# A change to a kernel

A Trainium2 kernel in raw Bass. Each change is traced through the code before it is run; then its result is given, and at the end why.

## The inputs

From the reference program:

~~~python
D_MODEL = 1024
BATCH = 1
SEQ = 512
DEPTH = 2
N_MEM = 256
HEAD_DIM = 64
MIX_WIDTH = 3 * D_MODEL // 4
MIX_HEADS = MIX_WIDTH // HEAD_DIM
MEM_HEADS = 4
MEM_WIDTH = MEM_HEADS * HEAD_DIM
NSA_KV_GROUPS = 4
NSA_GROUP_SIZE = MIX_HEADS // NSA_KV_GROUPS
KV_WIDTH = NSA_KV_GROUPS * HEAD_DIM
CMP_BLOCK = 32
CMP_STRIDE = 16
CMP_HIDDEN = 2 * HEAD_DIM
SEL_BLOCK = 64
SEL_TOPN = 16
WINDOW = 512
NSA_Q_BLOCK = 64
FORCE_SCORE = 1.0e4
NSA_IN = MIX_WIDTH + 6 * KV_WIDTH + 3 * MIX_HEADS + MEM_WIDTH
DECAY_LORA = 64
ICLR_LORA = 64
GATE_LORA = 160
RW_SHIFT = 3 * MIX_WIDTH + DECAY_LORA + ICLR_LORA + GATE_LORA
RW_IN = RW_SHIFT + MEM_WIDTH
GN_EPS = 64e-5
FFN_HIDDEN = -(-8 * D_MODEL // (3 * 256)) * 256
N_NSA = (DEPTH + 1) // 2
N_RWKV = DEPTH // 2
RMS_EPS = 1e-6
NEG_INF = -1e30
DEPTH_2 = 1
MEM_LEN = 256
D_MIX = D_MODEL
SSD_DIM = D_MIX // 2
SSD_HEAD_DIM = 64
SSD_HEADS = SSD_DIM // SSD_HEAD_DIM
SSD_GROUPS = 2
SSD_STATE = 64
CONV_K = 4
CHUNK = 128
SB_HEAD_DIM = 64
def setup_inputs(seed=0):
    out = dict(first_inputs(seed))
    for name, value in second_inputs(seed + 1).items():
        if name != "x":
            out[name + "_2"] = value
    return out
def setup_inputs(seed=0):
    import zlib
    import numpy as np
    out = dict(_drawn_inputs(seed))
    spreads = {}
    factors = {'norm_mem': 7.57,
     'rw_w2': 8.0,
     'rw_k_k': 2.924,
     'rw_lnx_b': 5.107,
     'norm_mix_g_2': 2.809,
     'conv_b_2': 4.397,
     'ssd_norm_g_2': 6.049,
     'sb_norm_g_2': 5.12,
     'norm_xa_g_2': 8.0,
     'norm_mem_g_2': 8.0,
     'norm_ff_g_2': 10.319,
     'final_g_2': 8.081}
    for name, (base, spread) in spreads.items():
        noise = np.random.default_rng([zlib.crc32(name.encode()), seed]).standard_normal(out[name].shape)
        drawn = base * np.exp(spread * noise) if base else spread * noise
        out[name] = __import__('jax').numpy.asarray(drawn.astype(out[name].dtype))
    for name, factor in factors.items():
        out[name] = (out[name] * factor).astype(out[name].dtype)
    return out
~~~

## The kernel

This version passes the check below. Parts that the changes do not touch are left out, as marked.

~~~python
import math
from contextlib import ExitStack
import numpy as np
import concourse.bass as bass
from concourse import mybir
F32 = mybir.dt.float32
F16 = mybir.dt.float16
BF16 = mybir.dt.bfloat16
ALU = mybir.AluOpType
ACT = mybir.ActivationFunctionType
AX = mybir.AxisListType
P = 128
D = 1024
KC = D // P
S = 512
# ... lines 16 to 66 left out
        self.n, self.bank, self.eng, self.order = n, n % NBANK, eng, order
        self.split = None
def block_stack(nc, a, out, upto=None):
    ctx = ExitStack()
    with ctx:
# ... lines 72 to 82 left out
        arena = sb("arena", [P, 54 * S])
# ... lines 84 to 87 left out
        blockones = sb("blockones", [P, P])
# ... lines 89 to 116 left out
        bank = [banks[:, i, :] for i in range(8)]
# ... lines 118 to 127 left out
        acc_full = sem("acc_full")
        evac_v = sem("evac_v")
# ... lines 130 to 173 left out
        chain_v = sem("chain_v")
# ... lines 175 to 200 left out
        rp_exp = sem("rp_exp")
# ... lines 202 to 204 left out
        rp_rk = sem("rp_rk")
# ... lines 206 to 298 left out
        vrow("rw_r_k", a["rw_r_k"].rearrange("l (c two) d -> (l c) (two d)", two=2), 6)
# ... lines 300 to 314 left out
        def col(name, j, p0=0, p1=P):
            return cols[p0:p1, vec[name] + j:vec[name] + j + 1]
# ... lines 317 to 340 left out
        dgain = lambda dn, k: col(dn["gain"][0], dn["gain"][1] + k)
# ... lines 342 to 465 left out
                    dd = dist[:, (TT - 1 - i) * P:S]
                    g0 = (1 + kind) * H1 + heads[0]
                    group((20, 22, 24, 6), (40, 42, 48), N=N, gates=[gates[:, i, g0 + 3 * w:g0 + 3 * w + 1] for w in range(2)],
                          first=([(ob[s_, :], vcb[:, h // R1, :], PTc[0:NCMP, h, :]) for h, s_ in zip(heads, sides)]
                                 if i == QORDER[0] and kind == 0 else None),
                          units=[dict(q=[x[s_, c, i * P:i * P + P] for x in qT], k=[x[s_, c // 3, 0:N] for x in kT_], D=dd,
                                      o=ob[s_, i * P:i * P + P], start=False, slope=slopes[h],
                                      v=[v_[:, t, h // R1 * HD:h // R1 * HD + HD] for t in range(i + 1)])
                                 for h, s_ in zip(heads, sides)],
                          evac=(ob, c) if (i == QORDER[-1] and kind == 1) else None, ob=(i == QORDER[0] and kind == 0),
                          copy_v=(kind == 1))
        def mem_groups(l, qm, pb, ptb, out_banks):
            for c in range(2):
                ob = out_banks[c]
                for i in range(TT):
                    group(pb, ptb, N=M, gates=None, first=None, ob=(i == 0), copy_v=False,
                          units=[dict(slope=1.0, q=qm[hf * HD:hf * HD + HD, c, i * P:i * P + P], k=kmT[l][hf * HD:hf * HD + HD, c, :],
                                      D=zeros[:, :], o=ob[hf * HD:hf * HD + HD, i * P:i * P + P], start=True,
                                      v=[vm[l][:, t, (2 * c + hf) * HD:(2 * c + hf + 1) * HD] for t in range(2)])
                                 for hf in range(2)],
                          evac=(ob, 6 + c) if i == TT - 1 else None)
        mem_groups(0, qmT, (20, 22, 24, 6), (40, 42, 48), bank[6:8])
        att_stage["nsa"].append(len(groups))
        def residual(w_dram, h, k):
            jobs = []
            per_panel = PANEL // k
            for c0 in range(0, D, per_panel):
                w = columns(w_dram, c0, per_panel, k)
                for c in range(per_panel // P):
                    t, mm, v = feature_tile(w, c * P, P, h, "v", k=k)
                    jobs.append((t, mm, (c0 // P) + c, v))
            return jobs
        def residual_half(w_dram, h, k, hf):
            ts = [tile("v") for _ in range(4)]
            ps = []
            for k0 in range(0, k, 4):
                kk = min(4, k - k0)
                w = columns(w_dram[k0 * P:(k0 + kk) * P, :], hf * 512, 512, kk)
                ps.append((w, k0, kk))
            return hf, ts, ps, h
        wo_jobs = [None, []]
        wo_jobs[0] = []
        wo0 = a["w_o"][0]
        for b in range(4):
            cs = slice(b * M, b * M + M)
            w = split_panel(KC, M, *[
                ((lambda s, gp=gp, e=e: s.rearrange("p (k n) -> p k n", k=KC)[sides[e], 3 * gp:3 * gp + 3, :]),
                 wo0[(6 * gp + 3 * e) * HD:(6 * gp + 3 * e + 3) * HD, cs].rearrange("(r d) n -> d r n", d=HD))
                for gp in range(2) for e in range(2)],
                ((lambda s: s.rearrange("p (k n) -> p k n", k=KC)[:, 6:8, :]),
                 wo0[MIX:MIX + M, cs].rearrange("(k p) n -> p k n", p=P)))
            for c in range(2):
                t, mm, v = feature_tile(w, c * P, P, hT, "v")
                wo_jobs[0].append((t, mm, 2 * b + c, v))
        hid = parts(0, 32)
        hraw = [blk(32, 2), blk(34, 2)]
        def swiglu(l):
            nm = deferred(xT, hF, ("norm2", l * KC), [acc_a], rows=rsb[:, :])
            jobs = []
            wi = a["w_ffn_in"][l]
            for b in range(FT):
                w = split_panel(KC, 2 * P, *[
                    ((lambda s, o=o: s.rearrange("p (k n) -> p k n", k=KC)[:, :, o * P:o * P + P]),
                     wi[:, o * FH + b * P:o * FH + b * P + P].rearrange("(k p) n -> p k n", p=P)) for o in range(2)])
                jobs.append((feature_tile(w, 0, P, hF, "v"), feature_tile(w, P, P, hF, "v"), b))
            return [nm, jobs, [], l * FT]
        ffn = [swiglu(0)]
        ffn[0][2] = [residual_half(a["w_ffn_out"][0], hid, FT, hf) for hf in range(2)]
        rT, kT7, vT7 = blk(0, 6), blk(6, 6), blk(12, 6)
        kkT, bT, bonT = blk(18, 6), blk(24, 6), blk(30, 6)
        lo, lo2, lo3, qm1 = blk(36)[:, 0, :], blk(37)[:, 0, :], blk(38)[:, 0, :], blk(39, 2)
        n1b = deferred(xT, hT, ("norm1", KC), [acc_a], rows=rsb[:, :])
        ffn[0].append(n1b)
        tzr = ntmp
        wr = a["rw_w_in"][0]
        rw_jobs = []
        def rw_panel(b):
            return columns(wr, b * M, M)
        def shift_job(w, c, j, m=P):
            dst = blk(j)[:, 0, :] if j < 18 else (lo, lo2, lo3)[j - 18][0:m, :]
# ... lines 546 to 553 stand in the diff
                rp_tiles[i - LORA0].update(w=tile("a"), a=tile("a"), g=tile("a"))
            for j in range(JP):
                if RP0[j] + 1 == i:
                    rp_tiles[j]["n"] = tile("v")
            for j in range(JP):
                if BON0[j] == i:
                    rp_tiles[j]["b"] = tile("v")
        w = rw_panel(9)
        for c in range(2):
            shift_job(w, c, 18 + c)
        w = columns(wr, 2560, 32)
        shift_job(w, 0, 20, 32)
        w = columns(wr, 2592, M)
        for c in range(2):
# ... lines 568 to 574 stand in the diff
                rw_tiles(len(rw_jobs) - 1)
        rw_tiles(len(rw_jobs))
        shift_n = {j: n for n, j in enumerate(x[4] for x in rw_jobs if x[4] is not None)}
        lw = blk(14, 3)[:, :, :].rearrange("p a w -> p (a w)")
        lw2 = blk(10, 2)[0:32, :, :].rearrange("p a w -> p (a w)")[:, 0:MIX]
        lora_dmas = [(lw[0:64, 0:MIX], a["rw_w2"][0]), (lw[64:128, 0:MIX], a["rw_a2"][0]),
                     (lw[:, MIX:2 * MIX], a["rw_g2"][0, 0:P, :]), (lw2, a["rw_g2"][0, P:160, :])]
        att_stage["mem1"] = [len(groups)]
        mem_groups(1, qm1, (18, 20, 22, 30), (24, 26, 28), [bank[7], bank[7]])
        att_stage["mem1"].append(len(groups))
        mem1 = groups[att_stage["mem1"][0]:]
        for i, g in enumerate(mem1):
            g["s"] = [bank[4][:, 0:M], bank[5][:, 0:M]]
            g["P"] = [blk((4, 5, 21)[i % 3])[:, 0, w * M:w * M + M] for w in range(2)]
            g["PTs"] = blk(22 + i % 2)[:, 0, :]
            g["PT"] = [g["PTs"][:, w * M:w * M + M] for w in range(2)]
        gT = blk(48, 6)
        second = [t_[:, 0:6, :].rearrange("p k s -> p (k s)").bitcast(F32) for t_ in (h_hi, h_lo)]
        tmp = [[blk(i)[:, 0, :] for i in ((41, 42, 43, 44, 45) if j % 2 == 0 else (36, 37, 38, *((16, 17) if j == 1 else (46, 47))))]
               for j in range(JP)]
        pc = sb("pc", [P, JP, NCH])
        mix = [arena[:, b * S:(b + JP) * S].bitcast(dt).rearrange("p (k w) -> p k w", k=JP)[:, :, 0:S]
               for b, dt in ((6, F16), (12, BF16))]
        chunk = lambda v, d: v[:, :, d * CH:d * CH + CH]
        jn = lambda v: v.rearrange("p (j n) -> p j n", j=JP)
        o_ = 36 * S
        own = [arena[:, o_ + i * 384:o_ + (i + 1) * 384] for i in range(11)]
        GA = [jn(arena[:, o_:o_ + 768]), jn(second[0][:, 0:768])]
        GK = [jn(arena[:, o_ + 768:o_ + 1536]), jn(second[0][:, 768:1536])]
        BT, KT, VT, TTf = ([jn(own[4 + i]), jn(second[1][:, i * 384:i * 384 + 384])] for i in range(4))
        Ym, Xm, Um = (jn(own[8 + i]) for i in range(3))
        o_ += 11 * 384
        T2 = arena[:, o_:o_ + 768].rearrange("p (h w n) -> p h w n", h=2, w=2)
        o_ += 768
        NALT = 3
        ALT = arena[:, o_:o_ + NALT * 384].rearrange("p (a n) -> p a n", a=NALT)
        state = sb("state", [P, JP, HD])
        EARLY = NBANK
        wo_jobs[1], wo_early = [], []
        of_mix = lambda p_, k: mix[p_][:, k, :] if k < JP else hT[p_][:, k, :]
        for c0 in range(0, D, M):
            w = columns(a["w_o"][1], c0, M)
            for c in range(M // P):
                t = tile("v")
                v = bank[t.bank][:]
                until_tile(w, t)
                prods = lambda ks: [(w[a_][:, k, c * P:c * P + P], of_mix(b_, k), w, k) for k in ks
                                    for a_, b_ in (("hi", 0), ("hi", 1), ("lo", 0))]
                if len(wo_early) < EARLY:
                    wo_early.append((t, v, prods((6, 7))))
                    wo_jobs[1].append((t, [(v, prods(range(JP)))], c0 // P + c, v))
                else:
                    wo_jobs[1].append((t, [(v, prods(range(KC)))], c0 // P + c, v))
        ffn.append(swiglu(1))
        r1row = blk(51)[:, 0, :]
        mem2_panel = rows_panel(a["mem_2"], 2)
        memT2, mn2 = blk(40, KC, M), parts(36, KC, M)
        rsbm2 = blk(49)[:, 0, M:2 * M]
        mem2_tiles = [tile("va"[k % 2]) for k in range(KC // 2)]
        until_tile(mem2_panel, mem2_tiles[-1])
        ffn[1][2].append(residual_half(a["w_ffn_out"][1], hid, FT, 0))
        mem2_norm = deferred(memT2, mn2, ("norm_mem_g_2", 0), [blk(49)[:, 0, 0:M]], n=M, eps_col=1, rows=rsbm2, colr=rcol[:, 8:10])
        kxT, vx = blk(44, 4, M), blk(46, 2)
        mem2_jobs = []
        for b in range(2):
            w = columns(a["w_xk_2"][0], b * M, M)
            for c in range(2):
                t, mm, v = feature_tile(w, c * P, P, mn2, "v", n=M)
                mem2_jobs.append((t, mm, kxT[:, 2 * b + c, :], v, None))
        for b in range(2):
            w = columns(a["w_xv_2"][0], b * M, M)
            t, mm, v = token_tile(w, 0, M, mn2, range(2), "va"[b % 2])
            mem2_jobs.append((t, mm, vx[:, :, b * M:b * M + M], v, range(2)))
        ffn[1][2].append(residual_half(a["w_ffn_out"][1], hid, FT, 1))
        n1f = deferred(xT, hT, ("norm_mix_g_2", 0), [acc_a, acc_b], rows=r1row, colr=rcol[:, 0:TT], gains=("final_norm", 0))
        ffn[1].append(n1f)
        tz2 = blk(24, 2)
        zT, xbc, q2, k2, v2 = blk(0, 4), blk(4, 6), blk(10, 4), blk(14, 4), blk(18, 4)
        wi2 = a["w_in_2"][0]
        z_jobs, conv_jobs, qkv_jobs = [], [], []
# ... lines 655 to 790 left out
        def _(pool):
# ... lines 792 to 828 left out
            link(ms(blockones[:], 0.0))
            for hf in range(2):
                s_ = slice(hf * HD, hf * HD + HD)
                link(ms(blockones[s_, s_], 1.0))
# ... lines 833 to 934 left out
        def _(pe):
# ... lines 936 to 947 left out
            def products(t, sums, nm=None):
                opened(t)
                for v, prods in sums:
                    for i, p in enumerate(prods):
                        if p[2] is not None:
                            arrived(p[2])
                        if nm is not None and (nm["j"], p[3]) not in seen:
                            seen.add((nm["j"], p[3]))
                            if p[3] < nm["k"]:
                                pe.wait_ge(nm["sem"], nm["c"] + p[3] + 1)
                        last = mm(v, p[0], p[1], start=(i == 0), stop=(i == len(prods) - 1))
                last.then_inc(acc_full, 1)
# ... lines 960 to 974 left out
            def gemm(jobs, nm=None, sums=None, at=0, then={}):
                for n, j in enumerate(jobs):
                    products(j[0], j[1], nm)
# ... lines 978 to 1108 left out
                last.then_inc(cmp_s, 1)
            def cmp_turned(xs):
                pe.wait_ge(cmp_w, 1)
                for x in xs:
                    if x >= 4:
                        pe.wait_ge((cmp_pt, cmp_ptv)[x % 2], (x - 4) // 2 + 1)
                    for i in range(TT):
                        last = nc.tensor.transpose(bank[4 + x % 4][0:NCMP, i * P:i * P + P], CU[:, i * H1 + x, :], ident[:])
                    last.then_inc(cmp_t, 1)
            gemm([gate_job])
            gemm(nsa_rest, then={1: cmp_scores, 6: lambda: cmp_turned(cmp_turns[0]),
                                 7: lambda: cmp_turned(cmp_turns[1]), 8: lambda: cmp_turned(cmp_turns[2])})
            if upto == "nsa":
                return
            read_out(pe, jobs_of(nsa_jobs))
            pe.wait_ge(qk_lo, sum(isinstance(j[2], list) for j in nsa_jobs))
            pe.wait_ge(consts, 2)
            pe.wait_ge(cmp_pt, 6)
            pe.wait_ge(cmp_ptv, 6)
            attention("nsa")
            pe.wait_ge(att_out, groups[att_stage["nsa"][1] - 1]["out0"] + 1)
            gemm(wo_jobs[0])
            def swiglu_pe(f):
                nm, jobs, halves, h0, then = f
                for g_, u_, j in jobs:
                    products(g_[0], g_[1], nm)
                    if j == 0:
                        row_sums(nm)
                    products(u_[0], u_[1])
                if f is ffn[1]:
                    arrived(mem2_panel)
                    for k, t in enumerate(mem2_tiles):
                        turned(t, [(bank[t.bank][:, (2 * kk + tt) * P:(2 * kk + tt) * P + P],
                                    mem2_panel["v"][:, tt, (2 * k + kk) * P:(2 * k + kk) * P + P])
                                   for kk in range(2) for tt in range(2)])
                split_sum(halves, h0)
            if upto == "wo0":
                return
            swiglu_pe(ffn[0])
            if upto == "l0":
                return
            def lora(j):
                if j == 0:
                    pe.wait_ge(lora_in, 2)
                    pe.wait_ge(lora_w, 16 * len(lora_dmas))
                t, s_ = rp_tiles[j], slice(j * P, j * P + P)
                b_ = lambda n: bank[t[n].bank][:]
                products(t["w"], [(b_("w"), [(lw[0:64, s_], lo[0:64, :], None)])])
                products(t["a"], [(b_("a"), [(lw[64:128, s_], lo[64:128, :], None)])])
                products(t["g"], [(b_("g"), [(lw[:, MIX + j * P:MIX + j * P + P], lo2, None),
                                             (lw2[:, j * P:j * P + P], lo3[0:32, :], None)])])
            def mem_scores(g):
                n = g["n"]
                if g is mem1[0]:
                    pe.wait_ge(evac_v, max(x[0].order for x in rw_jobs if x[4] is None) + 1)
                pe.wait_ge(att_exp, n)
                scored([(g["s"][w], u["q"], u["k"]) for w, u in enumerate(g["units"])]).then_inc(att_scores, 1)
            def mem_turn(g):
                n = g["n"]
                pe.wait_ge(att_weight, n + 1)
                pe.wait_ge(att_weight_p, n + 1)
                pe.wait_ge(att_copied, n)
                for w in range(2):
                    for t in range(2):
                        last = nc.tensor.transpose(bank[6][:, w * M + t * P:w * M + t * P + P], g["P"][w][:, t * P:t * P + P], ident[:])
                last.then_inc(att_turned, 1)
            def mem_values(g):
                n = g["n"]
                pe.wait_ge(att_copied, n + 1)
                if g is mem1[4]:
                    pe.wait_ge(mem_out, 1)
                for t in range(2):
                    for w, u in enumerate(g["units"]):
                        last = mm(u["o"], u["v"][t], g["PT"][w][:, t * P:t * P + P], start=(t == 0), stop=(t == 1),
                                  skip_group_check=True)
                last.then_inc(att_pv, 1)
            def rp_norm(j):
                t = rp_tiles[j]["n"]
                pe.wait_ge(rp_square, j + 1)
                products(t, [(bank[t.bank][:], [(blockones[:], tmp[j][1], None)])])
            def rp_bonus(j):
                t = rp_tiles[j]["b"]
                pe.wait_ge(rp_rk, j + 1)
                products(t, [(bank[t.bank][:], [(blockones[:], tmp[j][2], None)])])
            def rw_pieces(i):
                if 0 <= i - LORA0 < JP:
                    lora(i - LORA0)
                k = i - ATT0
                if 0 <= k < 8:
                    mem_scores(mem1[k])
                if 0 <= k - 2 < 8:
                    mem_turn(mem1[k - 2])
                if 0 <= k - 3 < 8:
                    mem_values(mem1[k - 3])
                for j in range(JP):
                    if RP0[j] + 1 == i:
                        rp_norm(j)
                for j in range(JP):
                    if BON0[j] == i:
                        rp_bonus(j)
            gemm(rw_jobs, n1b, n1b, then={i: lambda i=i: rw_pieces(i) for i in range(len(rw_jobs))})
            rw_pieces(len(rw_jobs))
            if upto == "rp":
                return
            read_out(pe, [rp_tiles[-1]["b"]])
            pe.wait_ge(rp_done, JP)
            halves2 = [slice(0, HD), slice(HD, P)]
            def small_mm(out_bank, lf, rf, pairs=range(JP), j0=0, c0=0):
                for j in pairs:
                    for hs in halves2:
                        o = c0 + (j - j0) * HD
                        last = mm(out_bank[hs, o:o + HD], lf(hs, j), rf(hs, j), start=True, stop=True)
                return last
            AR = arena[:, 0:24 * S].rearrange("p (w j t) -> p w j t", w=4, j=6)
            half = [range(0, 3), range(3, 6)]
            Tg = lambda w_: (lambda hs, j: T2[hs, j // 3, w_, j % 3 * HD:j % 3 * HD + HD])
            def gram(c, name, src, b0):
                for j in range(JP):
                    for hs in halves2:
                        o = bank[b0 + j // 3][hs, (j % 3) * P:(j % 3) * P + P]
                        cs = slice(c * CH, c * CH + CH)
                        last = mm(o.rearrange("p (w t) -> p w t", w=2), src[hs, j, cs], AR[hs, 0:4:3, j, cs], start=True, stop=True)
                last.then_inc(rc_t, 1)
            def tok(c, src, b_, turn=lambda hs: ident[hs, hs]):
                cs = slice(c * CH, c * CH + CH)
                small_mm(b_, lambda hs, j: src[hs, j, cs], lambda hs, j: turn(hs)).then_inc(rc_t, 1)
            def gn_squared(d):
                pe.wait_ge(gn_square, d + 1)
                mm(jn(bank[7][:, 0:384]), blockones[:], chunk(kkT, d), start=True, stop=True).then_inc(gn_sum, 1)
            def wo_mem(early):
                for t, v, prods in early:
                    opened(t)
                    for i, p in enumerate(prods):
                        arrived(p[2])
                        mm(v, p[0], p[1], start=(i == 0), stop=False, skip_group_check=True)
            for c in range(NCH + 1):
                prep, d = c < NCH, c - 1
                e = d % 2
                ds = slice(d * CH, d * CH + CH)
                if d >= 0:
                    pe.wait_ge(rc_a, RC_A.at("tokv", d))
                    if d:
                        pe.wait_ge(rs_v, RS_V.at("s", d - 1))
                    for j in range(JP):
                        for hs in halves2:
                            o = bank[6][hs, j * HD:j * HD + HD]
                            mm(o, GK[e][hs, j, HD:P], VT[e][hs, j, :], start=True, stop=False)
                            last = mm(o, kkT[hs, j, ds], state[hs, j, :], start=False, stop=True)
                    last.then_inc(rs_t, 1)
                if prep:
                    gram(c, "ga", bT, 0)
                if d >= 0:
                    pe.wait_ge(rs_v, RS_V.at("x", d))
                    pe.wait_ge(rc_v, RC_V.at("t51b", d))
                    if d:
                        pe.wait_ge(gn_root, d)
                    small_mm(bank[7], lambda hs, j: TTf[e][hs, j, :], lambda hs, j: Xm[hs, j, :]).then_inc(rs_t, 1)
                if prep:
                    gram(c, "gk", kT7, 2)
                if d >= 0:
                    pe.wait_ge(rs_a, d + 1)
                    for j in range(JP):
                        for hs in halves2:
                            o = bank[6][hs, j * HD:j * HD + HD]
                            mm(o, state[hs, j, :], rT[hs, j, ds], start=True, stop=False)
                            mm(o, VT[e][hs, j, :], GK[e][hs, j, 0:HD], start=False, stop=False)
                            last = mm(o, Um[hs, j, :], GA[e][hs, j, 0:HD], start=False, stop=True)
                    last.then_inc(rs_t, 1)
                if prep:
                    tok(c, bT, bank[4])
                    tok(c, kT7, bank[5])
# ... lines 1280 to 1453 left out
        def _(act):
# ... lines 1455 to 1477 left out
            def square(dn, k):
                for i, acc in enumerate(dn["accs"]):
# ... lines 1480 to 1486 left out
                    A(to, dn["src"][:, k, 0:dn["n"]], ACT.Square,
                      scale=col(dn["gains"][0], k) if i else 1.0).then_inc(d_sq, 1)
# ... lines 1489 to 1699 left out
            def lora(j):
                t, to = rp_tiles[j], (bonT[:, j, :], bT[:, j, :])
# ... lines 1702 to 1727 left out
            def rp_squares(j):
# ... lines 1729 to 1731 left out
                A(tmp[j][1], kT7[:, j, :], ACT.Square, scale=col("rw_k_k", j)).then_inc(rp_square, 1)
            def rp_factors(j):
                t2_, t3_, t4_, t5_, t6_ = tmp[j]
# ... lines 1735 to 1740 left out
                A(t3_, bonT[:, j, :], ACT.Exp, scale=S0).then_inc(rp_exp, 1)
            def rw_pieces(i):
# ... lines 1743 to 1745 left out
                for j in range(JP):
                    if RP0[j] + 2 == i:
# ... lines 1748 to 1752 left out
                for j in range(JP):
                    if RP0[j] == i:
# ... lines 1755 to 1771 left out
            def gn_squares(d):
                act.wait_ge(rs_v, RS_V.at("y", d))
                A(chunk(kkT, d), chunk(rT, d), ACT.Square).then_inc(gn_square, 1)
# ... lines 1775 to 1780 left out
            def gn_high(d):
                act.wait_ge(gn_out, d + 1)
                A(chunk(mix[0], d), chunk(rT, d), ACT.Copy).then_inc(mix_hi, 1)
            for c in range(NCH + 1):
# ... lines 1785 to 1799 left out
                for l in range(1, 6):
# ... lines 1801 to 1804 left out
                    if c == 0:
                        for j in ((0,), (1,), (2,), (3,), (4, 5))[l - 1]:
                            act.wait_ge(gn_shift, j + 1)
                            A(gT[:, j, :], gT[:, j, :], ACT.Copy, scale=col("rw_lnx_w", j)).then_inc(gn_gain, 1)
# ... lines 1809 to 1834 left out
            for n, (t, _, dst, v, c) in enumerate(conv_jobs):
                split_to(splits_until(t.split + AHEAD, t.split))
                act.wait_ge(evac_v, t.order + 1)
                A(dst, tz2[:, n % 2, :], ACT.Identity, scale=col("conv_w_2", 18 + c), bias=col("conv_b_2", c)).then_inc(conv_a, 1)
# ... lines 1839 to 1876 left out
            for u in range(4 * NP):
# ... lines 1878 to 1900 left out
                if u == 15:
                    for k in range(4):
                        act.wait_ge(ssd_scaled, k + 1)
                        A(h_hi[:, k, :], zT[:, k, :], ACT.Identity, scale=col("ssd_norm_g_2", k)).then_inc(ssd_cast, 1)
# ... lines 1905 to 1937 left out
        def _(dve):
# ... lines 1939 to 2188 left out
            if upto == "nsa":
                return
            m = wo_jobs[0][0][0].split
            split_to(splits_until(m + AHEAD, m))
            attention("nsa")
            add_residual(wo_jobs[0], ffn[0][0])
            def swiglu_dve(f):
                nm, jobs, halves, h0, then = f
                for g_, u_, j in jobs:
                    tile_in(g_[0])
                    if j == 0:
                        dve.wait_ge(d_root, nm["r"] + 1)
                    if j >= 2:
                        dve.wait_ge(hid_lo, h0 + j - 1)
                    V.scalar_tensor_tensor(hraw[0][:, j % 2, :], g_[2], 1.0 / HS, rsb[:, :], ALU.mult, ALU.mult).then_inc(evac_v, 1)
                    if j:
                        hidden(h0 + j - 1)
                    tile_in(u_[0])
                    V.scalar_tensor_tensor(hraw[1][:, j % 2, :], u_[2], 1.0 / HS, rsb[:, :], ALU.mult, ALU.mult).then_inc(evac_v, 1)
                    dve.wait_ge(evac_v, u_[0].order + 1)
                    dve.wait_ge(silued, h0 + j + 1)
                    V.tensor_tensor(hraw[1][:, j % 2, :], hraw[1][:, j % 2, :], hraw[0][:, j % 2, :], ALU.mult).then_inc(hid_f32, 1)
                hidden(h0 + FT - 1)
                if f is ffn[1]:
                    for k, t in enumerate(mem2_tiles):
                        if t.eng == "v":
                            copy_out(t, memT2[:, 2 * k:2 * k + 2, :], bank[t.bank][:].rearrange("p (k m) -> p k m", k=2))
                    for k in range(KC):
                        low(mem2_norm, k)
                add_half(halves[0], then)
                if f is ffn[1]:
                    m = mem2_jobs[0][0].split
                    split_to(splits_until(m + AHEAD, m))
                    dve.wait_ge(d_root, mem2_norm["r"] + 1)
                    plain(mem2_jobs, rsbm2, 8)
                add_half(halves[1], then)
            if upto == "wo0":
                return
            swiglu_dve(ffn[0])
            if upto == "l0":
                return
            shift_jobs = [x for x in rw_jobs if x[4] is not None]
            def mix_shifted(n):
                _, _, dst, _, j, m = shift_jobs[n]
                dve.wait_ge(shifted, n + 1)
                V.scalar_tensor_tensor(dst[:, 1:S], tzr[0:m, n % 2, 0:S - 1], MUC(j)[0:m], dst[:, 1:S],
                                       ALU.mult, ALU.add).then_inc(mixed, 1)
            def mem_shape(g):
                dve.wait_ge(att_scores, g["n"] + 1)
                for w in range(2):
                    last = V.tensor_tensor_reduce(g["s"][w], g["s"][w], zeros[:, :], -1.0, 3.0e38,
                                                  ALU.add, ALU.min, g["st"][:, 0, w:w + 1])
                last.then_inc(att_max, 1)
            def mem_weigh(g):
                st = g["st"]
                dve.wait_ge(att_exp, g["n"] + 1)
                dve.wait_ge(att_weight_p, g["n"] - 2)
                V.reciprocal(st[:, 3, :], st[:, 2, :]).then_inc(att_share, 1)
                dve.wait_ge(att_share, g["n"] + 1)
                V.tensor_scalar(g["P"][0], g["P"][0], st[:, 3, 0:1], None, ALU.mult).then_inc(att_weight, 1)
            def mem_take(c):
                dve.wait_ge(att_pv, mem1[4 * c + 3]["n"] + 1)
                V.tensor_copy(qm1[:, c, :], bank[7]).then_inc(mem_out, 1)
            def rp_bound(j):
                t2_, t3_, t4_, t5_, t6_ = tmp[j]
                t = rp_tiles[j]["n"]
                t0_ = bonT[:, j, :]
                dve.wait_ge(rp_sigma, j + 1)
                if j >= 2:
                    dve.wait_ge(rp_done, j - 1)
                link(V.tensor_tensor_scan(t5_, keep[:], t0_, 0.0, ALU.mult, ALU.add))
                V.tensor_tensor(t0_, t5_, t0_, ALU.subtract).then_inc(rp_scan, 1)
                tile_in(t)
                V.tensor_scalar(t2_, bank[t.bank][:], 1.0e-24, None, ALU.max).then_inc(evac_v, 1)
            def rp_keys(j):
                t2_, t3_, t4_, t5_, t6_ = tmp[j]
                t1_ = bT[:, j, :]
                dve.wait_ge(rp_root, j + 1)
                dve.wait_ge(mixed, shift_n[j] + 1)
                link(V.scalar_tensor_tensor(kkT[:, j, :], kT7[:, j, :], col("rw_k_k", j), t2_, ALU.mult, ALU.mult))
                link(V.tensor_scalar(t2_, t1_, -1.0, col("rw_k_a", j), ALU.add, ALU.mult))
                V.tensor_tensor(t1_, kkT[:, j, :], t1_, ALU.mult)
                link(V.scalar_tensor_tensor(kT7[:, j, :], t2_, 1.0, kT7[:, j, :], ALU.add, ALU.mult))
                V.scalar_tensor_tensor(t4_, rT[:, j, :], col("rw_r_k", j), kT7[:, j, :], ALU.mult, ALU.mult).then_inc(rp_rk, 1)
            def rp_rest(j):
                t2_, t3_, t4_, t5_, t6_ = tmp[j]
                dve.wait_ge(rp_exp, j + 1)
                dve.wait_ge(rp_rk, j + 1)
                V.tensor_tensor(bT[:, j, :], bT[:, j, :], t6_, ALU.mult)
                V.tensor_tensor(kT7[:, j, :], kT7[:, j, :], t6_, ALU.mult)
                V.tensor_tensor(rT[:, j, :], rT[:, j, :], t5_, ALU.mult)
                V.tensor_copy(pc[:, j, :], t5_[:, CH - 1:S:CH])
                V.scalar_tensor_tensor(kkT[:, j, :], kkT[:, j, :], -1.0, t3_, ALU.mult, ALU.mult).then_inc(rp_done, 1)
            def rp_bonus(j):
                t = rp_tiles[j]["b"]
                dve.wait_ge(mixed, shift_n[12 + j] + 1)
                tile_in(t)
                V.tensor_tensor(bonT[:, j, :], vT7[:, j, :], bank[t.bank][:], ALU.mult).then_inc(evac_v, 1)
            def rw_pieces(i):
                k = i - ATT0
                if 0 <= k - 1 < 8:
                    mem_weigh(mem1[k - 1])
                if 0 <= k < 8:
                    mem_shape(mem1[k])
                for j in range(JP):
                    if RP0[j] + 1 == i:
                        rp_bound(j)
                for j in range(JP):
                    if BON0[j] == i:
                        rp_bonus(j)
                for j in range(JP):
                    if RP0[j] + 3 == i:
                        rp_keys(j)
                        rp_rest(j)
                if k - 3 in (3, 7):
                    mem_take((k - 3) // 4)
            n, pending = 0, None
            for i, (t, _, dst, v, j, m) in enumerate(rw_jobs):
                tile_in(t)
                if i == 0:
                    dve.wait_ge(d_root, n1b["r"] + 1)
                    dve.wait_ge(consts, 3)
                if j is None:
                    V.scalar_tensor_tensor(dst, v, m / HS, rsb[:, :], ALU.mult, ALU.mult).then_inc(evac_v, 1)
                else:
                    if n >= 2:
                        dve.wait_ge(mixed, n - 1)
                    V.scalar_tensor_tensor(tzr[0:m, n % 2, :], v, 1.0 / HS, rsb[0:m, :], ALU.mult, ALU.mult).then_inc(evac_v, 1)
                if pending is not None:
                    mix_shifted(pending)
                pending = None if j is None else n
                n += j is not None
                rw_pieces(i)
            mix_shifted(pending)
            rw_pieces(len(rw_jobs))
            dve.wait_ge(rp_done, JP)
            if upto == "rp":
                return
            h3_ = lambda v: v.rearrange("p (h j n) -> p h j n", h=2, j=3)
            eyes = eye2[:].unsqueeze(1).unsqueeze(1).broadcast_to([P, 2, 3, HD])
            cm = causal.unsqueeze(1).broadcast_to([P, 3, P])
            def mask(c, name, dst, b0):
                dve.wait_ge(rc_t, RC_T.at(name, c))
                for q_ in range(2):
                    last = V.tensor_tensor(dst[:, 3 * q_:3 * q_ + 3, :],
                                           bank[b0 + q_][:, 0:384].rearrange("p (j n) -> p j n", j=3), cm, ALU.mult)
                last.then_inc(rc_v, 1)
            GN_V = Steps(gn_v, "root", "gain")
            def gn_shifts(j):
                V.scalar_tensor_tensor(bonT[:, j, :], bonT[:, j, :], col("rw_lnx_b", j), gT[:, j, :],
                                       ALU.add, ALU.mult).then_inc(gn_shift, 1)
            def gn_rooted(d):
                dve.wait_ge(gn_root, d + 1)
                V.tensor_tensor(chunk(rT, d), chunk(rT, d), chunk(bT, d), ALU.mult).then_inc(gn_v, 1)
            def gn_gained(d):
                dve.wait_ge(gn_gain, JP)
                dve.wait_ge(gn_v, GN_V.at("root", d))
                V.tensor_tensor(chunk(rT, d), chunk(rT, d), chunk(gT, d), ALU.mult).then_inc(gn_v, 1)
            def gn_shifted(d):
                dve.wait_ge(gn_v, GN_V.at("gain", d))
                V.tensor_tensor(chunk(rT, d), chunk(rT, d), chunk(bonT, d), ALU.add).then_inc(gn_out, 1)
            def gn_rest(d):
                dve.wait_ge(mix_hi, d + 1)
                V.tensor_tensor(chunk(mix[1], d), chunk(rT, d), chunk(mix[0], d), ALU.subtract).then_inc(gn_lo, 1)
            read_out(dve, [x["b"] for x in rp_tiles] + [x["g"] for x in rp_tiles])
            for c in range(NCH + 1):
                prep, d = c < NCH, c - 1
# ... lines 2356 to 2367 left out
                if d >= 0:
                    dve.wait_ge(rs_t, RS_T.at("y", d))
                    V.tensor_copy(rT[:, :, ds], jn(bank[6][:, 0:384])).then_inc(rs_v, 1)
# ... lines 2371 to 2426 left out
            for k in range(4):
                V.scalar_tensor_tensor(xT[:, k, :], xT[:, k, :], col("final_norm", k), r1row, ALU.mult, ALU.mult)
# ... lines 2429 to 2434 left out
            def conv_taps(n):
# ... lines 2436 to 2438 left out
                for s_ in (1, 2):
                    link(V.scalar_tensor_tensor(dst[:, s_:S], v[:, 0:S - s_], col("conv_w_2", 6 * (3 - s_) + c), dst[:, s_:S],
                                                ALU.mult, ALU.add))
                V.scalar_tensor_tensor(dst[:, 3:S], v[:, 0:S - 3], col("conv_w_2", c), dst[:, 3:S],
                                       ALU.mult, ALU.add).then_inc(conv_v, 1)
            for n, (t, _, dst, v) in enumerate(z_jobs):
# ... lines 2445 to 2448 left out
                V.scalar_tensor_tensor(xT[:, 4 + n, :], xT[:, 4 + n, :], col("final_norm", 4 + n), r1row, ALU.mult, ALU.mult)
# ... lines 2450 to 2556 left out
            for k in range(4):
                dve.wait_ge(ssd_cast, k + 1)
                V.scalar_tensor_tensor(h_lo[:, k, :], zT[:, k, :], col("ssd_norm_g_2", k), h_hi[:, k, :],
# ... lines 2560 to 2626 left out
~~~

## The check

Each version is built for the chip and then run in the instruction-level simulator with its race detector on. The run must end, and the outputs must be finite and agree with the reference within bounds. A version can fail by a data race, a semaphore race, a deadlock, NaN or inf, wrong values, a read of memory that it has not written, or a refusal by the build. The simulator fills memory that was never written with NaN and refuses most reads of bytes that still belong to an earlier tile.

## Change 1, to the kernel above

~~~diff
--- before.py
+++ after.py
@@ -546,8 +546,8 @@
             t, mm, v = feature_tile(w, c * P, m, hT, "v", m=m)
             rw_jobs.append((t, mm, dst, v, j, m))
         LORA0, ATT0 = 4, 5
-        RP0 = (7, 9, 12, 14, 17, 18)
-        BON0 = (12, 13, 18, 19, 22, 23)
+        RP0 = (7, 9, 12, 14, 16, 18)
+        BON0 = (18, 19, 20, 21, 22, 23)
         rp_tiles = [{} for _ in range(JP)]
         def rw_tiles(i):
             if 0 <= i - LORA0 < JP:
@@ -568,7 +568,7 @@
             t, mm, v = feature_tile(w, c * P, P, hT, "v")
             rw_jobs.append((t, mm, qm1[:, c, :], v, None, HD ** -0.5))
         rw_tiles(LORA0)
-        for b in (3, 0, 4, 6, 1, 5, 7, 2, 8):
+        for b in (3, 0, 4, 1, 5, 2, 6, 7, 8):
             w = rw_panel(b)
             for c in range(2):
                 shift_job(w, c, 2 * b + c)
~~~

### Trace

1. The hunks. Hunk 1: `RP0[4]` goes from 17 to 16, and `BON0` goes from (12, 13, 18, 19, 22, 23) to (18, 19, 20, 21, 22, 23). This moves the rw pieces of PE, ACT and DVE, the order of the "n" and "b" tiles, and the reads of `tmp[j][2]`. Hunk 2: the panel order becomes 3, 0, 4, 1, 5, 2, 6, 7, 8. This renumbers the jobs that write arena blocks 2 to 5 and 10 to 15, and `shift_n`.

2. Job numbers. Jobs 0 to 4 are lo, lo2, lo3 and two qm1 tiles. After the change the k chunks 0 to 5 are jobs 5, 6, 9, 10, 13, 14; the r chunks are 7, 8, 11, 12, 15, 16; the v chunks are 17 to 22. In all there are 23 jobs, and `rw_pieces(23)` closes.

3. Are r and k mixed in time? DVE issues `mix_shifted(pending)` for job i-1 before `rw_pieces(i)`. `rp_keys` runs at RP0+3 = 10, 12, 15, 17, 19, 21, while the r chunks are mixed at 8, 9, 12, 13, 16, 17. `dve.wait_ge(mixed, shift_n[j] + 1)` is met, and each k chunk precedes its r chunk. No hang here.

4. Is v ready for the bonus? The v chunks are mixed at 18 to 23, exactly BON0, and `mix_shifted` precedes `rw_pieces` in the same trip. The last, j=5 at 23, follows `mix_shifted(pending)`. This is sound.

5. Do r chunks 4 and 5 (blocks 4, 5) now land on live mem1 scratch? `g["P"]` uses blocks 4, 5, 21. The last reader, `mem_turn(mem1[7])`, is on PE at i=14 and reads block 5. Job 15 writes block 4 and job 16 block 5, both only after their tile's `acc_full`, which PE posts later. The skill page on TensorE says MATMULs start and complete in program order, so this closes. Chunks 10 and 11 at jobs 13, 14 overwrite `lw2`, last read by `lora(5)` at i=9; the same order closes it.

6. Does a bonus still find its own operand? PE's `rp_bonus(j)` reads `tmp[j][2]`, guarded by `pe.wait_ge(rp_rk, j + 1)`. Even j share blocks 41 to 45, so `tmp[0][2]`, `tmp[2][2]` and `tmp[4][2]` are all block 43; odd j share block 38. The writer is `rp_keys`, through `V.scalar_tensor_tensor(t4_, ...)`. Writes to block 43 come at DVE trips 10, 15, 19; PE reads come at 18, 20, 22. Formerly reads at 12, 18, 22 fell between writes at 10, 15, 20. Now the bonus of j=0 at 18 reads what j=2 wrote at 15, and the bonus of j=2 at 20 comes after the write of j=4 at 19. Block 38 has writes at 12, 17, 21 and reads at 19, 21, 23, so j=1 also reads j=3's product.

7. Are those accesses at least ordered? The tiles run job16, job17, n4, job18, b0, job19, n5, b1, job20, b2. The rotating tiles appear to use four banks, since `cmp_turned` and mem1 take banks 4 and up beside gemm; `opened` itself is left out. For b0 the tile four back is job16, evacuated in trip 16 after `rp_keys(2)`: ordered, but stale. For b2 the tile four back is job19, evacuated at the start of trip 19, before `rp_keys(4)` in that trip. Job20 waits for b0 only. The `rp_rk` wait for j=2 asks for 3, which `rp_keys(2)` supplies. `rp_keys(4)` waits on `rp_root` and `mixed`, not on b2; DVE takes b2 only in trip 20. So the DVE write of block 43 and the PE read of it for b2 have no order either way.

8. The odd pair: at trip 21 DVE runs `rp_bonus(3)`, whose `tile_in` waits for b3, before `rp_keys(5)`; that write is ordered.

9. Does `RP0[4]` = 16 hurt alone? `rp_bound(4)` at 17 waits for `rp_done` 3, supplied at trip 15. The ACT waits of `rp_squares` are left out. Nothing printed hangs.

10. Weighing. Two faults stand: wrong bonus for j=0, 1 on every schedule, and the unordered write and read of block 43 between `rp_keys(4)` and PE's bonus of j=2. The detector meets the latter during the run, before outputs are compared. The forecast is a data race, with wrong values as the alternative should a left-out wait order the pair.

Verdict before the run: it fails with a data race (chance of passing: 3 in 100).

### Result

The version failed with a data race.

~~~text
RaceCondition: Single-core race (core 0)
WRITE(arena) without proper synchronization with prior op READ(arena) which is PE instruction #4408, but this WRITE is only synchronized with PE instructions through #4383.
Prior Instruction I-6363 :  PE Matmult wait:S[evac_v]>=122 out=[dt.float32@banks_set+1536:[[4096, 128], [1, 512]]] in=[dt.float32@arena_set+22016:[[27648, 128], [1, 512]], dt.float32@blockones_set:[[128, 128], [1, 128]]] start_tensor_calc=True stop_tensor_calc=True tile_size=(128, 128) tile_position=(0, 0)  update:S[acc_full]++1
Current Instruction I-19006 : DVE TensorScalarPtr wait:S[chain_v]>=45 out=[dt.float32@arena_set+22016:[[27648, 128], [1, 512]]] in=[dt.float32@arena_set+2048:[[27648, 128], [1, 512]], dt.float32@cols_set+164:[[320, 128], [1, 1]], dt.float32@arena_set+5120:[[27648, 128], [1, 512]]] op0=AluOpType.mult reverse0=False op1=AluOpType.mult reverse1=False apply_transpose=False is_tensor_scalar_addr=False is_scalar_tensor_tensor=True is_tensor_tensor_scan=False negate_second_output=False  update:S[rp_rk]++1
~~~

## Trying a fix

Steps 6 and 7 found it: arena+22016 is block 43; PE #4408 is the bonus of j=2, and the DVE write is `rp_keys(4)`. Each product must survive until `BON0[j]`; `bonT[:, j, :]` is per-j and free once `rp_exp` reaches j+1.

~~~diff
--- before.py
+++ after.py
@@ -1190,5 +1190,5 @@
                 t = rp_tiles[j]["b"]
                 pe.wait_ge(rp_rk, j + 1)
-                products(t, [(bank[t.bank][:], [(blockones[:], tmp[j][2], None)])])
+                products(t, [(bank[t.bank][:], [(blockones[:], bonT[:, j, :], None)])])
             def rw_pieces(i):
                 if 0 <= i - LORA0 < JP:
@@ -2270,5 +2270,6 @@
                 V.tensor_tensor(t1_, kkT[:, j, :], t1_, ALU.mult)
                 link(V.scalar_tensor_tensor(kT7[:, j, :], t2_, 1.0, kT7[:, j, :], ALU.add, ALU.mult))
-                V.scalar_tensor_tensor(t4_, rT[:, j, :], col("rw_r_k", j), kT7[:, j, :], ALU.mult, ALU.mult).then_inc(rp_rk, 1)
+                dve.wait_ge(rp_exp, j + 1)
+                V.scalar_tensor_tensor(bonT[:, j, :], rT[:, j, :], col("rw_r_k", j), kT7[:, j, :], ALU.mult, ALU.mult).then_inc(rp_rk, 1)
             def rp_rest(j):
                 t2_, t3_, t4_, t5_, t6_ = tmp[j]
~~~

All six products now keep separate blocks, 30 to 35, so both parities are mended. `rp_exp` orders the write after ACT's read of `bonT`; `rp_rk` orders PE's read, and `tile_in` orders the final `bonT` write after that read. The order and memory total stay. The new wait would hang only if ACT's left-out lines made `rp_factors(j)` wait for `rp_rk` j+1, which is unlikely. Another left-out reader of `bonT` is the remaining risk. Chance of passing: 87 in 100.

The patched version passed the check.

The run confirms that the version patched with both hunks together, not run on a chip, passes with the change's order kept. The patch cures the fault: each product has its own block until its bonus, for odd j as well. It gives up the freedom to form that product before `rp_exp`. The forecast's "unlikely" hang was a guess at left-out ACT lines; the pass shows none, and no race with a left-out reader of `bonT`. Neither hunk was tested alone.

## Why change 1 failed

The deciding rule, from the code, is that a shared `tmp[j][2]` block may be rewritten only after PE's read of it for the bonus, which DVE knows once it has taken that bonus or a later tile. Before the change the trips gave this: j=2 was taken at 18, ahead of the rewrite at 20. After it the bonus is taken at 20 and the rewrite stands at 19. The reported race needs both moves: with `RP0[4]` left at 17 the rewrite would stand at 20, where `rw_pieces` calls `rp_bonus` before `rp_keys`.

A chip could be harmed too, since nothing there orders the pair: the Trainium skill's architecture page calls unsynchronised access by parallel engines a real hazard.

The trace in hindsight. Step 7 decided it: "the DVE write of block 43 and the PE read of it for b2 have no order either way". Its tile order also fits the gap of 25 between the two PE numbers, likely the 24 products of job 20 plus b2.

Step 6 is false where it says the bonus of j=2 "comes after the write of j=4 at 19": the message has that read as the prior operation. Step 7 corrects this by finding no order.

No run showed the stale bonus of j=0 and j=1, since the race ended the first. "On every schedule" rests on four rotating banks and on `opened`, which is left out, so it stays likely. Step 9 left the ACT waits of `rp_squares` open; the patched version keeps `RP0[4]` = 16 and ran to its end.

To carry over. When a consumer is moved later, or the next writer earlier, in a schedule over scratch shared by several iterations, list each block's write and read trips, and check that each rewrite is ordered after the last read of the value that it replaces.
